# A change to a kernel

A Trainium2 kernel in Tile. Each change is traced through the code before it is run; then its result is given, and at the end why.

## The inputs

From the reference program:

~~~python
D_MODEL = 2048
BATCH = 1
SEQ = 256
DEPTH = 1
GRID_W = 64
CTX_LEN = 256
CONV_WIDTH = D_MODEL // 2
CONV_TAPS = 3
N_DIFF_HEADS = 8
DIFF_HEAD_DIM = 64
ATTN_WIDTH = N_DIFF_HEADS * 2 * DIFF_HEAD_DIM
ROPE_THETA = 10000.0
AXIS_ROT = DIFF_HEAD_DIM // 2
Q_BLOCK = 128
RMS_EPS = 1e-6
QK_SCALE = DIFF_HEAD_DIM ** -0.5
A_OFF = 0
Q_OFF = A_OFF + 4 * CONV_WIDTH
K_OFF = Q_OFF + ATTN_WIDTH
V_OFF = K_OFF + ATTN_WIDTH
ZB_OFF = V_OFF + ATTN_WIDTH
G_OFF = ZB_OFF + ATTN_WIDTH
PROJ_COLS = G_OFF + 2 * D_MODEL
kernel_name = "hybrid_shortconv_diffattn_dit_block"
_drawn_inputs = setup_inputs
def setup_inputs(seed: int = 0) -> dict:
    key = jax.random.key(seed)
    ks = jax.random.split(key, 14)
    f32 = jnp.float32
    x = jax.random.normal(ks[0], (BATCH, SEQ, D_MODEL), f32)
    c = jax.random.normal(ks[1], (BATCH, D_MODEL), f32)
    ctx = jax.random.normal(ks[2], (BATCH, CTX_LEN, D_MODEL), f32)
    c_ctx = jax.random.normal(ks[3], (D_MODEL,), f32)
    w_ada = jax.random.normal(ks[4], (DEPTH, D_MODEL, 3 * D_MODEL), f32) * (0.5 * D_MODEL ** -0.5)
    b_ada = jax.random.normal(ks[5], (DEPTH, 3 * D_MODEL), f32) * 0.01
    w_in = jax.random.normal(ks[6], (DEPTH, D_MODEL, PROJ_COLS), f32) * (D_MODEL ** -0.5)
    conv_w = jax.random.normal(ks[7], (DEPTH, CONV_TAPS, CONV_WIDTH), f32) * (CONV_TAPS ** -0.5)
    diff_lambda = jax.random.normal(ks[8], (DEPTH, 4, DIFF_HEAD_DIM), f32) * 0.1
    subln_w = 1.0 + 0.01 * jax.random.normal(ks[9], (DEPTH, 2 * DIFF_HEAD_DIM), f32)
    w_out_a = jax.random.normal(ks[10], (DEPTH, CONV_WIDTH, D_MODEL), f32) * (CONV_WIDTH ** -0.5)
    w_out_b = jax.random.normal(ks[11], (DEPTH, ATTN_WIDTH, D_MODEL), f32) * (ATTN_WIDTH ** -0.5)
    w_o = jax.random.normal(ks[12], (DEPTH, D_MODEL, D_MODEL), f32) * (D_MODEL ** -0.5)
    final_norm_w = 1.0 + 0.01 * jax.random.normal(ks[13], (D_MODEL,), f32)
    return {"x": x, "c": c, "ctx": ctx, "c_ctx": c_ctx, "w_ada": w_ada, "b_ada": b_ada,
            "w_in": w_in, "conv_w": conv_w, "diff_lambda": diff_lambda, "subln_w": subln_w,
            "w_out_a": w_out_a, "w_out_b": w_out_b, "w_o": w_o, "final_norm_w": final_norm_w}
def setup_inputs(seed=0):
    import zlib
    import numpy as np
    out = dict(_drawn_inputs(seed))
    spreads = {}
    factors = {'b_ada': 7.352, 'diff_lambda': 8.0, 'subln_w': 8.0, 'final_norm_w': 5.563}
    for name, (base, spread) in spreads.items():
        noise = np.random.default_rng([zlib.crc32(name.encode()), seed]).standard_normal(out[name].shape)
        drawn = base * np.exp(spread * noise) if base else spread * noise
        out[name] = __import__('jax').numpy.asarray(drawn.astype(out[name].dtype))
    for name, factor in factors.items():
        out[name] = (out[name] * factor).astype(out[name].dtype)
    return out
~~~

## The kernel

This version passes the check below. Lines that stand in the diff are not repeated here, as marked.

~~~python
import math
from contextlib import ExitStack
import numpy as np
import concourse.bass as bass
import concourse.tile as tile
from concourse import mybir
from concourse._compat import with_exitstack
F32 = mybir.dt.float32
F32R = mybir.dt.float32r
BF16 = mybir.dt.bfloat16
AF = mybir.ActivationFunctionType
ALU = mybir.AluOpType
AX = mybir.AxisListType
P = 128
D = 2048
T = 256
KT = D // P
GROUPS = [(0, 1), (1, 1), (2, 2), (4, 4), (8, 4), (12, 4)]
CONVW = 1024
NH = 8
HD = 64
A_XA, A_GB, A_GC, A_ZA = 0, 1024, 2048, 3072
Q_OFF, K_OFF, V_OFF, ZB_OFF, G_OFF = 4096, 5120, 6144, 7168, 8192
# ... lines 24 to 31 stand in the diff
    row = np.repeat(np.arange(rows, dtype=f), 64)
    col = np.tile(np.arange(64, dtype=f), rows)
    inv = np.power(f(10000.0), -np.arange(0, 32, 2, dtype=f) / f(32)).astype(f)
    ar, ac = row[:, None] * inv, col[:, None] * inv
    ang = np.concatenate([ar, ar, ac, ac], axis=-1).astype(f)
    cos, sin = np.cos(ang).astype(f), np.sin(ang).astype(f)
    sign = np.where((np.arange(64) % 32) < 16, f(-1), f(1))
    k = np.zeros((P, C_ALL), f)
    k[:, C_COS:C_COS + T] = np.concatenate([cos.T, cos.T], 0)
    k[:, C_SIN:C_SIN + T] = np.concatenate([(sin * sign).T, (sin * sign).T], 0)
# ... lines 42 to 78 stand in the diff
        s = sm.tile([P, width], F32, tag="rs_s", name=f"{name}_s")
        A.activation(s, v, AF.Sqrt)
        r = sm.tile([P, width], F32, tag="rs_r", name=f"{name}_r")
        V.reciprocal(r, s)
        t = sm.tile([P, width], F32, tag="rs_t", name=f"{name}_t")
        V.tensor_tensor(t, r, r, op=ALU.mult)
        V.tensor_tensor(t, t, v, op=ALU.mult)
        V.tensor_scalar(t, t, -0.5, 1.5, op0=ALU.mult, op1=ALU.add)
# ... lines 87 to 106 stand in the diff
        return xin
    def prepare_tokens(xin, s, t):
        junk = sm.tile([P, D], BF16, tag="b4", name=f"junk{s}{t}")
        ssq = sm.tile([P, 1], F32, tag="ssq", name=f"ssq{s}{t}")
        A.activation(junk, xin, AF.Square, accum_out=ssq)
# ... lines 112 to 175 stand in the diff
            for i in range(nk):
# ... lines 177 to 420 stand in the diff
    import concourse.bacc as _bacc
    from concourse.bass_utils import run_bass_kernel_spmd as _run
    nc = _bacc.Bacc("TRN2", target_bir_lowering=False, num_devices=1)
    arrays, args = {}, []
    given = {n: np.ascontiguousarray(inputs[n]) for n in _INS} | {"consts": shape_constants()}
    for name, a in given.items():
        arrays[f"in_{name}_dram"] = a
        args.append(nc.dram_tensor(f"in_{name}_dram", a.shape, mybir.dt.from_np(a.dtype), kind="ExternalInput").ap())
    args.append(nc.dram_tensor("out_0_dram", (1, T, D), F32, kind="ExternalOutput").ap())
    with tile.TileContext(nc) as tc:
        block_kernel(tc, *args)
    r = _run(nc, [arrays], core_ids=[0])
    return r.results[0]["out_0_dram"]
~~~

## The check

Each version is built for the chip and then run in the instruction-level simulator with its race detector on. The run must end, and the outputs must be finite and agree with the reference within bounds. A version can fail by a data race, a semaphore race, a deadlock, NaN or inf, wrong values, a read of memory that it has not written, or a refusal by the build. The simulator fills memory that was never written with NaN and refuses most reads of bytes that still belong to an earlier tile. Tile gives a tile its slot at its first write; tiles of one tag take their slots in the order in which the code first writes them, while other ready work may be reordered; a deadlock over slots is found when the kernel is built.

## Change 1, to the kernel above

~~~diff
--- before.py
+++ after.py
@@ -24,8 +24,11 @@
 EPS = 1e-6
 QK_SCALE = HD ** -0.5
 LAM_INIT = 0.8 - 0.6 * math.exp(0.0)
-C_COS, C_SIN, C_SEL, C_SELB, C_ID = 0, 256, 512, 514, 642
+C_ID, C_SEL, C_ONE, C_COS, C_SIN = 0, 128, 130, 258, 514
 C_ALL = 770
+RAWB, T1B = 6, 5
+AHEAD_RAW, AHEAD_SPLIT = 5, 3
+ATT0, ATTS = 1, 3
 def shape_constants():
     f = np.float32
     rows = T // 64
@@ -42,37 +45,113 @@
     p = np.arange(P)
     for s in range(2):
         k[:, C_SEL + s] = (p % 32 == s)
-    k[:, C_SELB:C_SELB + P] = (p % 32 == 0)[:, None]
+    k[:, C_ONE:C_ONE + P] = 1.0
     k[:, C_ID:C_ID + P] = np.eye(P, dtype=f)
     return k
 @with_exitstack
 def block_kernel(ctx: ExitStack, tc: tile.TileContext, x, c, cx, c_ctx, w_ada, b_ada, w_in, conv_w,
                  diff_lambda, subln_w, w_out_a, w_out_b, w_o, final_w, consts, out):
     nc = tc.nc
-    V, A = nc.vector, nc.scalar
+    V, A, G, E = nc.vector, nc.scalar, nc.gpsimd, nc.tensor
     one = ctx.enter_context(tc.tile_pool(name="one", bufs=1))
-    wp = ctx.enter_context(tc.tile_pool(name="wp", bufs=2))
+    wp = ctx.enter_context(tc.tile_pool(name="wp", bufs=4))
     sm = ctx.enter_context(tc.tile_pool(name="sm", bufs=2))
-    ps = ctx.enter_context(tc.tile_pool(name="ps", bufs=4, space=bass.MemoryType.PSUM))
-    pm = ctx.enter_context(tc.tile_pool(name="pm", bufs=2, space=bass.MemoryType.PSUM))
-    def bank(name="mm"):
-        return ps.tile([P, 512], F32, tag="mm", name=name)
-    def misc(name="misc"):
-        return pm.tile([P, 512], F32, tag="misc", name=name)
+    ps = ctx.enter_context(tc.tile_pool(name="ps", bufs=8, space=bass.MemoryType.PSUM))
+    def bank(name):
+        return ps.tile([P, 512], F32, tag="bank", name=name)
+    specs, made = {}, {}
+    def later(name, shape, tag, dtype=F32):
+        specs[name] = (shape, dtype, tag)
+        def get():
+            if name not in made:
+                made[name] = one.tile(shape, dtype, tag=tag, name=name)
+            return made[name]
+        return get
+    plan = []
+    def do(fn, *args):
+        plan.append((None, lambda _, fn=fn, args=args: fn(*args)))
+    def use(spec, fn):
+        plan.append((spec, fn))
+    def split(raw, hi, lo):
+        A.copy(hi, raw)
+        V.tensor_tensor(lo, raw, hi.bitcast(F32), op=ALU.subtract)
+    def piece(w, k0, nk, c0, name, dst=None):
+        return (w, k0, nk, c0, 512, name, True, dst)
+    def rawpiece(w, k0, nk, c0, width, name):
+        return (w, k0, nk, c0, width, name, False, None)
+    def run_plan(ahead_raw, ahead_split):
+        loads = [s for s, _ in plan if s is not None]
+        raws, parts = {}, {}
+        state = {"raw": 0, "split": 0}
+        def advance(done):
+            while True:
+                if state["split"] < min(len(loads), done + ahead_split) and state["split"] < state["raw"]:
+                    n = state["split"]
+                    w, k0, nk, c0, width, name, two, dst = loads[n]
+                    raw = raws.pop(n)
+                    if two:
+                        hi, lo = dst() if dst else (wp.tile([P, nk, 512], F32R, tag="hi", name=f"hi_{name}"),
+                                         wp.tile([P, nk, 512], F32R, tag="lo", name=f"lo_{name}"))
+                        split(raw, hi, lo)
+                        parts[n] = (hi, lo)
+                    else:
+                        parts[n] = raw
+                    state["split"] += 1
+                elif state["raw"] < min(len(loads), state["split"] + ahead_raw):
+                    n = state["raw"]
+                    w, k0, nk, c0, width, name, two, dst = loads[n]
+                    raw = wp.tile([P, nk, width], F32, tag="raw", name=f"raw_{name}", bufs=RAWB)
+                    nc.sync.dma_start(raw, w[k0 * P:(k0 + nk) * P, c0:c0 + width].rearrange("(k p) n -> p k n", p=P))
+                    raws[n] = raw
+                    state["raw"] += 1
+                else:
+                    return
+        n = 0
+        for spec, fn in plan:
+            if spec is None:
+                fn(None)
+            else:
+                advance(n)
+                fn(parts.pop(n))
+                n += 1
+        plan.clear()
     cst = one.tile([P, C_ALL], F32, name="cst")
     nc.sync.dma_start(cst, consts)
     cosT, sinT = cst[:, C_COS:C_COS + T], cst[:, C_SIN:C_SIN + T]
-    sel, selb = cst[:, C_SEL:C_SEL + 2], cst[:, C_SELB:C_SELB + P]
-    ident = cst[:, C_ID:C_ID + P]
+    sel, ident = cst[:, C_SEL:C_SEL + 2], cst[:, C_ID:C_ID + P]
+    H = one.tile([P, 2, KT, 2, T], F32R, name="H")
     NV = 105
-    vec = one.tile([P, P], F32, tag="h1", name="vec")
-    nc.sync.dma_start(vec[0:16, :], c.rearrange("b (k p) -> (b k) p", p=P))
-    nc.sync.dma_start(vec[16:32, :], c_ctx.rearrange("(k p) -> k p", p=P))
-    nc.sync.dma_start(vec[32:80, :], b_ada.rearrange("b (k p) -> (b k) p", p=P))
-    nc.sync.dma_start(vec[80:104, :], conv_w.rearrange("b t (k p) -> (b t k) p", p=P))
-    nc.sync.dma_start(vec[104:105, :], subln_w)
-    dl = one.tile([P, 4, HD], F32, tag="h0", name="dl")
-    nc.sync.dma_start(dl, diff_lambda.rearrange("b f d -> b (f d)").broadcast_to([P, 4 * HD]).rearrange("p (f d) -> p f d", d=HD))
+    vec = one.tile([P, P], F32, tag="vv0", name="vec")
+    nc.scalar.dma_start(vec[0:16, :], c.rearrange("b (k p) -> (b k) p", p=P))
+    nc.scalar.dma_start(vec[16:32, :], c_ctx.rearrange("(k p) -> k p", p=P))
+    nc.scalar.dma_start(vec[32:80, :], b_ada.rearrange("b (k p) -> (b k) p", p=P))
+    nc.scalar.dma_start(vec[80:104, :], conv_w.rearrange("b t (k p) -> (b t k) p", p=P))
+    nc.scalar.dma_start(vec[104:105, :], subln_w)
+    dl = one.tile([P, 4, HD], F32, tag="vv1", name="dl")
+    nc.scalar.dma_start(dl, diff_lambda.rearrange("b f d -> b (f d)").broadcast_to([P, 4 * HD])
+                        .rearrange("p (f d) -> p f d", d=HD))
+    vt_ps = bank("vt_ps")
+    E.transpose(vt_ps[:, :NV], vec[0:NV, :], ident[0:NV, 0:NV])
+    vt = one.tile([P, NV], F32, name="vt")
+    V.tensor_copy(vt, vt_ps[:, :NV])
+    bT, convT = vt[:, 32:80], vt[:, 80:104]
+    subT = one.tile([P, 1], F32, name="subT")
+    V.tensor_scalar(subT, vt[:, 104:105], 1.0 - LAM_INIT, None, op0=ALU.mult)
+    cT = one.tile([P, KT, 32], F32, name="cT")
+    G.memset(cT, 0.0)
+    csg = one.tile([P, 32], F32, name="csg")
+    A.activation(csg, vt[:, 0:32], AF.Sigmoid)
+    V.tensor_tensor(cT[:, :, 0:2].rearrange("p k s -> p s k"), vt[:, 0:32].rearrange("p (s k) -> p s k", s=2),
+                    csg.rearrange("p (s k) -> p s k", s=2), op=ALU.mult)
+    lam2 = one.tile([P, 2], F32, name="lam2")
+    lpr = sm.tile([P, 2, HD], F32, tag="b2", name="lpr")
+    V.tensor_tensor(lpr, dl.rearrange("p (a b) d -> p a b d", b=2)[:, :, 0, :],
+                    dl.rearrange("p (a b) d -> p a b d", b=2)[:, :, 1, :], op=ALU.mult)
+    V.tensor_reduce(lam2, lpr, AX.X, ALU.add)
+    A.activation(lam2, lam2, AF.Exp)
+    nlam = one.tile([P, 1], F32, name="nlam")
+    V.tensor_tensor(nlam, lam2[:, 1:2], lam2[:, 0:1], op=ALU.subtract)
+    V.tensor_scalar(nlam, nlam, -LAM_INIT, None, op0=ALU.add)
     def rstd_of(ssq, n, width, name):
         v = sm.tile([P, width], F32, tag="rs_v", name=f"{name}_v")
         V.tensor_scalar(v, ssq, 1.0 / n, EPS, op0=ALU.mult, op1=ALU.add)
@@ -87,20 +166,9 @@
         r2 = sm.tile([P, width], F32, tag="rs_r2", name=f"{name}_r2")
         V.tensor_tensor(r2, r, t, op=ALU.mult)
         return r2
-    lam2 = one.tile([P, 2], F32, name="lam2")
-    lpr = sm.tile([P, 2, HD], F32, tag="b2", name="lpr")
-    V.tensor_tensor(lpr, dl.rearrange("p (a b) d -> p a b d", b=2)[:, :, 0, :],
-                    dl.rearrange("p (a b) d -> p a b d", b=2)[:, :, 1, :], op=ALU.mult)
-    V.tensor_reduce(lam2, lpr, AX.X, ALU.add)
-    A.activation(lam2, lam2, AF.Exp)
-    nlam = one.tile([P, 1], F32, name="nlam")
-    V.tensor_tensor(nlam, lam2[:, 1:2], lam2[:, 0:1], op=ALU.subtract)
-    V.tensor_scalar(nlam, nlam, -LAM_INIT, None, op0=ALU.add)
-    XT0 = one.tile([P, KT, T], F32, tag="xt0", name="XT0")
-    XT1 = [one.tile([P, KT // 2, T], F32, tag=f"xt1{n}", name=f"XT1{n}") for n in "ab"]
-    H = [one.tile([P, KT, 2, T], F32R, tag=f"h{s}", name=f"H{s}") for s in range(2)]
+    XT = [one.tile([P, KT // 2, T], F32, tag=f"xt{n}", name=f"XT{n}") for n in range(4)]
     def xt(s, k, n):
-        return XT0[:, k:k + n, :] if s == 0 else XT1[k // 8][:, k % 8:k % 8 + n, :]
+        return XT[2 * s + k // 8][:, k % 8:k % 8 + n, :]
     def load_tokens(s, t):
         xin = one.tile([P, D], F32, tag=("kT", "vv")[s] + str(t), name=f"xin{s}{t}")
         nc.sync.dma_start(xin, (x, cx)[s][0, t * P:(t + 1) * P, :])
@@ -112,64 +180,41 @@
         r = rstd_of(ssq, D, 1, f"r{s}{t}")
         V.tensor_scalar(xin, xin, r, None, op0=ALU.mult)
         for g in range(KT // 4):
-            pt = misc(f"xt_{s}{t}{g}")
+            pt = bank(f"xt_{s}{t}{g}")
             for i in range(4):
                 k = g * 4 + i
-                nc.tensor.transpose(pt[:, i * P:(i + 1) * P], xin[:, k * P:(k + 1) * P], ident)
+                E.transpose(pt[:, i * P:(i + 1) * P], xin[:, k * P:(k + 1) * P], ident)
             A.copy(xt(s, g * 4, 4)[:, :, t * P:(t + 1) * P], pt.rearrange("p (k q) -> p k q", q=P))
-    for s in range(2):
-        for t in range(2):
-            prepare_tokens(load_tokens(s, t), s, t)
-    vt_ps = misc("vt_ps")
-    nc.tensor.transpose(vt_ps[:, :NV], vec[0:NV, :], ident[0:NV, 0:NV])
-    vt = one.tile([P, NV], F32, name="vt")
-    V.tensor_copy(vt, vt_ps[:, :NV])
-    bT = vt[:, 32:80]
-    convT = vt[:, 80:104]
-    subT = one.tile([P, 1], F32, name="subT")
-    V.tensor_scalar(subT, vt[:, 104:105], 1.0 - LAM_INIT, None, op0=ALU.mult)
-    cT = one.tile([P, KT, 32], F32, name="cT")
-    V.memset(cT, 0.0)
-    csg = one.tile([P, 32], F32, name="csg")
-    A.activation(csg, vt[:, 0:32], AF.Sigmoid)
-    V.tensor_tensor(cT[:, :, 0:2].rearrange("p k s -> p s k"), vt[:, 0:32].rearrange("p (s k) -> p s k", s=2),
-                    csg.rearrange("p (s k) -> p s k", s=2), op=ALU.mult)
-    def load_raw(w, r0, nk, c0, width, name):
-        raw = wp.tile([P, nk, width], F32, tag="raw", name=f"raw_{name}", bufs=3)
-        nc.sync.dma_start(raw, w[r0:r0 + nk * P, c0:c0 + width].rearrange("(k p) n -> p k n", p=P))
-        return raw
-    def split(raw, hi, lo):
-        A.copy(hi, raw)
-        V.tensor_tensor(lo, raw, hi.bitcast(F32), op=ALU.subtract)
-    def load_split(w, k0, nk, c0, name):
-        raw = load_raw(w, k0 * P, nk, c0, 512, name)
-        hi = wp.tile([P, nk, 512], F32R, tag="hi", name=f"hi_{name}")
-        lo = wp.tile([P, nk, 512], F32R, tag="lo", name=f"lo_{name}")
-        split(raw, hi, lo)
-        return hi, lo
     scT = one.tile([P, KT, 2], F32, name="scT")
     shT = one.tile([P, KT, 2], F32, name="shT")
-    def ada_rows(c0, width, name):
-        pa = misc(f"ada_{name}")
-        n = 2048 // width
-        for k in range(KT):
-            if k % n == 0:
-                raw = load_raw(w_ada[0], k * P, n, c0, width, f"ada_{name}{k}")
-            i = k % 4
-            nc.tensor.matmul(pa[32 * i:32 * i + 32, 0:width], cT[:, k, :], raw[:, k % n, :],
-                             start=k < 4, stop=k >= KT - 4)
-        row = sm.tile([P, width], F32, tag="b2", name=f"arow_{name}")
-        V.tensor_copy(row, pa[:, 0:width])
-        return row
-    def ada_cols(k0, nk, part):
-        row = ada_rows(part * D + k0 * P, nk * P, f"{part}_{k0}")
-        pt = misc(f"adat_{part}_{k0}")
-        for i in range(nk):
-            nc.tensor.matmul(pt[:, 2 * i:2 * i + 2], row[:, i * P:(i + 1) * P], sel, start=True, stop=True)
-        dst = (shT, scT)[part][:, k0:k0 + nk, :]
-        b = bT[:, part * KT + k0:part * KT + k0 + nk].unsqueeze(2).broadcast_to([P, nk, 2])
-        V.scalar_tensor_tensor(dst, pt[:, 0:2 * nk].rearrange("p (k s) -> p k s", s=2), float(part), b,
-                               op0=ALU.add, op1=ALU.add)
+    def ada_items(k0, nk, part):
+        width = nk * P
+        per = min(KT, 1024 // width)
+        box = {}
+        items = []
+        def fn(kk):
+            def f(raw):
+                if kk == 0:
+                    box["pa"] = bank(f"ada_{part}_{k0}")
+                pa = box["pa"]
+                for i in range(per):
+                    k = kk + i
+                    q = 32 * (k % 4)
+                    E.matmul(pa[q:q + 32, 0:width], cT[:, k, :], raw[:, i, :], start=k < 4, stop=k >= KT - 4)
+                if kk + per == KT:
+                    row = sm.tile([P, width], F32, tag="b2", name=f"arow_{part}_{k0}")
+                    V.tensor_copy(row, pa[:, 0:width])
+                    pt = bank(f"adat_{part}_{k0}")
+                    for i in range(nk):
+                        E.matmul(pt[:, 2 * i:2 * i + 2], row[:, i * P:(i + 1) * P], sel, start=True, stop=True)
+                    dst = (shT, scT)[part][:, k0:k0 + nk, :]
+                    b = bT[:, part * KT + k0:part * KT + k0 + nk].unsqueeze(2).broadcast_to([P, nk, 2])
+                    V.scalar_tensor_tensor(dst, pt[:, 0:2 * nk].rearrange("p (k s) -> p k s", s=2), float(part), b,
+                                           op0=ALU.add, op1=ALU.add)
+            return f
+        for kk in range(0, KT, per):
+            items.append((rawpiece(w_ada[0], kk, per, part * D + k0 * P, width, f"ada{part}_{k0}_{kk}"), fn(kk)))
+        return items
     def modulate(k0, nk):
         for s in range(2):
             hf = sm.tile([P, nk, T], F32, tag="b4", name=f"hf{k0}{s}")
@@ -177,244 +222,356 @@
                 k = k0 + i
                 V.tensor_scalar(hf[:, i, :], xt(s, k, 1)[:, 0, :], scT[:, k, s:s + 1], shT[:, k, s:s + 1],
                                 op0=ALU.mult, op1=ALU.add)
-            split(hf, H[s][:, k0:k0 + nk, 0, :], H[s][:, k0:k0 + nk, 1, :])
-    def cols_by_tokens(ps_out, hi, lo, i, cs, m, first, last):
-        full = m.rearrange("p a t -> p (a t)")
+            split(hf, H[:, s, k0:k0 + nk, 0, :], H[:, s, k0:k0 + nk, 1, :])
+    kT = [later(f"kT{j}", [P, 4, 2, T], f"kT{j}") for j in range(2)]
+    vv = [later(f"vv{j}", [P, 4, 512], f"vv{j}") for j in range(2)]
+    def add_into(dst, pb, first):
         if first:
-            nc.tensor.matmul(ps_out, hi[:, i, cs], full, start=True, stop=False)
-        nc.tensor.matmul(ps_out[:, T:2 * T], lo[:, i, cs], m[:, 0, :], start=False, stop=first and last)
-        if not first:
-            nc.tensor.matmul(ps_out, hi[:, i, cs], full, start=False, stop=last)
+            A.copy(dst, pb)
+        else:
+            V.tensor_tensor(dst, pb, dst, op=ALU.add)
+    def kv_items(k0, nk, j, is_v):
+        box = {}
+        per = min(nk, 2)
+        off = (V_OFF if is_v else K_OFF) + j * 512
+        def fn(kk):
+            def f(parts):
+                hi, lo = parts
+                for b in range(4):
+                    if kk == k0:
+                        box[b] = bank(f"{'kv'[is_v]}{k0}_{j}{b}")
+                    pb = box[b]
+                    for i in range(per):
+                        k = kk + i
+                        first, last = k == k0, k == k0 + nk - 1
+                        if is_v:
+                            ts = slice((b % 2) * P, (b % 2) * P + P)
+                            hh, hl = H[:, b // 2, k, 0, ts], H[:, b // 2, k, 1, ts]
+                            ops = ((hh, hi[:, i, :]), (hh, lo[:, i, :]), (hl, hi[:, i, :]))
+                        else:
+                            cs = slice(b * P, (b + 1) * P)
+                            mh, ml = H[:, :, k, 0, :], H[:, :, k, 1, :]
+                            ops = ((hi[:, i, cs], mh), (hi[:, i, cs], ml), (lo[:, i, cs], mh))
+                        for n, (l, r) in enumerate(ops):
+                            E.matmul(pb, l, r, start=first and n == 0, stop=last and n == 2)
+                    if kk + per == k0 + nk:
+                        add_into(vv[j]()[:, b, :] if is_v else kT[j]()[:, b].rearrange("p s t -> p (s t)"), pb, k0 == 0)
+            return f
+        return [(piece(w_in[0], kk, per, off, f"{'kv'[is_v]}{j}_{kk}"), fn(kk)) for kk in range(k0, k0 + nk, per)]
     def joined(pb, name, dst=None):
-        half = sm.tile([P, T], F32, tag="t1", bufs=5, name=f"half_{name}")
+        half = sm.tile([P, T], F32, tag="t1", bufs=T1B, name=f"half_{name}")
         A.copy(half, pb[:, T:2 * T])
-        full = sm.tile([P, T], F32, tag="t1", bufs=5, name=f"full_{name}") if dst is None else dst
+        full = sm.tile([P, T], F32, tag="t1", bufs=T1B, name=f"full_{name}") if dst is None else dst
         V.tensor_tensor(full, pb[:, 0:T], half, op=ALU.add)
         return full
-    def project(w, c0, nk, mov, evac, name):
-        pbs = [bank(f"{name}_{ct}") for ct in range(4)]
-        for kq in range(nk // 4):
-            hi, lo = load_split(w, kq * 4, 4, c0, f"{name}{kq}")
-            for ct in range(4):
-                for i in range(4):
-                    k = kq * 4 + i
-                    cols_by_tokens(pbs[ct], hi, lo, i, slice(ct * P, (ct + 1) * P), mov(k), k == 0, k == nk - 1)
-                if kq == nk // 4 - 1:
-                    evac(ct, pbs[ct])
+    def project_items(w, c0, nk, mov, evac, name):
+        box = {}
+        def fn(kk):
+            def f(parts):
+                hi, lo = parts
+                for ct in range(4):
+                    cs = slice(ct * P, (ct + 1) * P)
+                    if kk == 0:
+                        box[ct] = bank(f"{name}_{ct}")
+                    pb = box[ct]
+                    for i in range(2):
+                        k = kk + i
+                        m = mov(k)
+                        full = m.rearrange("p a t -> p (a t)")
+                        if k == 0:
+                            E.matmul(pb, hi[:, i, cs], full, start=True, stop=False)
+                        E.matmul(pb[:, T:2 * T], lo[:, i, cs], m[:, 0, :], start=False, stop=False)
+                        if k > 0:
+                            E.matmul(pb, hi[:, i, cs], full, start=False, stop=k == nk - 1)
+                    if kk + 2 == nk:
+                        evac(ct, pb)
+            return f
+        return [(piece(w, kk, 2, c0, f"{name}_{kk}"), fn(kk)) for kk in range(0, nk, 2)]
     def h_lat(k):
-        return H[0][:, k]
-    kT = [one.tile([P, 4, 2, T], F32, tag=f"kT{j}", name=f"kT{j}") for j in range(2)]
-    vv = [one.tile([P, 4, 512], F32, tag=f"vv{j}", name=f"vv{j}") for j in range(2)]
-    def keys(k0, nk, j):
-        hi, lo = load_split(w_in[0], k0, nk, K_OFF + j * 512, f"k{k0}{j}")
-        for ct in range(4):
-            for s in range(2):
-                pb = bank(f"k{k0}{j}{ct}{s}")
-                for i in range(nk):
-                    cols_by_tokens(pb, hi, lo, i, slice(ct * P, (ct + 1) * P), H[s][:, k0 + i], i == 0, i == nk - 1)
-                dst = kT[j][:, ct, 1 - s, :]
-                if k0 == 0:
-                    A.copy(dst, pb[:, T:2 * T])
-                else:
-                    V.tensor_tensor(dst, pb[:, T:2 * T], dst, op=ALU.add)
-                V.tensor_tensor(dst, pb[:, 0:T], dst, op=ALU.add)
-    def values(k0, nk, j):
-        hi, lo = load_split(w_in[0], k0, nk, V_OFF + j * 512, f"v{k0}{j}")
-        for tt in range(4):
-            s, t = 1 - tt // 2, tt % 2
-            pb = bank(f"v{k0}{j}{tt}")
-            for i in range(nk):
-                hh = H[s][:, k0 + i, 0, t * P:(t + 1) * P]
-                hl = H[s][:, k0 + i, 1, t * P:(t + 1) * P]
-                nc.tensor.matmul(pb, hl, hi[:, i, :], start=i == 0, stop=False)
-                nc.tensor.matmul(pb, hh, lo[:, i, :], start=False, stop=False)
-                nc.tensor.matmul(pb, hh, hi[:, i, :], start=False, stop=i == nk - 1)
-            dst = vv[j][:, tt, :]
-            if k0 == 0:
-                A.copy(dst, pb)
-            else:
-                V.tensor_tensor(dst, pb, dst, op=ALU.add)
+        return H[:, 0, k]
     def rope(dst, t, name):
-        sh = sm.tile([P, T], F32, tag="t1", bufs=5, name=f"rope_{name}")
+        sh = sm.tile([P, T], F32, tag="t1", bufs=T1B, name=f"rope_{name}")
         V.stream_shuffle(sh, t, [i ^ 16 for i in range(32)])
         V.tensor_tensor(sh, sh, sinT, op=ALU.mult)
         V.tensor_tensor(dst, t, cosT, op=ALU.mult)
         V.tensor_tensor(dst, dst, sh, op=ALU.add)
-    ada_cols(*GROUPS[0], 1)
-    ada_cols(*GROUPS[0], 0)
-    modulate(*GROUPS[0])
+    xins = {}
+    def token_load(s, t):
+        xins[s, t] = load_tokens(s, t)
+    for s in range(2):
+        for t in range(2):
+            token_load(s, t)
+    first_sc, first_sh = ada_items(*GROUPS[0], 1), ada_items(*GROUPS[0], 0)
+    for it in first_sc + first_sh:
+        use(*it)
+    for s in range(2):
+        for t in range(2):
+            do(prepare_tokens, xins[s, t], s, t)
+    do(modulate, *GROUPS[0])
     for n, g in enumerate(GROUPS):
-        more = n + 1 < len(GROUPS)
-        keys(*g, 0)
-        if more:
-            ada_cols(*GROUPS[n + 1], 1)
-        keys(*g, 1)
-        if more:
-            ada_cols(*GROUPS[n + 1], 0)
-            modulate(*GROUPS[n + 1])
-        values(*g, 0)
-        values(*g, 1)
-    for h in range(NH):
-        kl = kT[h // 4][:, h % 4, 1, :]
+        nxt = []
+        if n + 1 < len(GROUPS):
+            nxt = ada_items(*GROUPS[n + 1], 1) + ada_items(*GROUPS[n + 1], 0)
+        kk = kv_items(*g, 0, False) + kv_items(*g, 1, False)
+        per = -(-len(nxt) // len(kk))
+        for i, it in enumerate(kk):
+            use(*it)
+            for a in nxt[i * per:(i + 1) * per]:
+                use(*a)
+        if nxt:
+            do(modulate, *GROUPS[n + 1])
+        for it in kv_items(*g, 0, True) + kv_items(*g, 1, True):
+            use(*it)
+    def rope_k(h):
+        kl = kT[h // 4]()[:, h % 4, 0, :]
         rope(kl, kl, f"k{h}")
-    qT = one.tile([P, NH, T], F32, tag="xt1a", name="qT")
+    qT = later("qT", [P, NH, T], "xt0")
     def q_evac(j):
         def f(ct, pb):
             h = j * 4 + ct
-            rope(qT[:, h, :], joined(pb, f"q{h}"), f"q{h}")
+            rope(qT()[:, h, :], joined(pb, f"q{h}"), f"q{h}")
         return f
     for j in range(2):
-        project(w_in[0], Q_OFF + j * 512, KT, h_lat, q_evac(j), f"q{j}")
-    osb = one.tile([P, 2, NH, P], F32, tag="xt1b", name="osb")
-    def attention(h, t):
+        for n, it in enumerate(project_items(w_in[0], Q_OFF + j * 512, KT, h_lat, q_evac(j), f"q{j}")):
+            use(*it)
+            if n >= 2 and n % 2 == 0 or n == 7:
+                do(rope_k, j * 4 + min(n // 2 - 1, 3) + (n == 7))
+    def osb(t):
+        return qT().rearrange("p h (t e) -> p t h e", e=P)[:, t]
+    att = {}
+    def scores(h, t):
         n = f"{h}{t}"
-        sc = pm.tile([P, 2, 512], F32, tag="sc", name=f"sc{n}", bufs=1)
-        for m in range(2):
-            rows = slice(m * HD, (m + 1) * HD)
-            nc.tensor.matmul(sc[:, m, :], qT[rows, h, t * P:(t + 1) * P],
-                             kT[h // 4][rows, h % 4, :, :].rearrange("p s t -> p (s t)"), start=True, stop=True)
-        mx = sm.tile([P, 2], F32, tag="mx", name=f"mx{n}")
-        V.tensor_reduce(mx, sc, AX.X, ALU.max)
-        V.tensor_scalar(mx, mx, -QK_SCALE, None, op0=ALU.mult)
         e = sm.tile([P, 2, 512], F32, tag="b4", name=f"e{n}")
         sums = sm.tile([P, 2], F32, tag="sums", name=f"sums{n}")
+        mx = sm.tile([P, 2], F32, tag="mx", name=f"mx{n}")
         for m in range(2):
-            A.activation(e[:, m, :], sc[:, m, :], AF.Exp, bias=mx[:, m:m + 1], scale=QK_SCALE,
-                         accum_out=sums[:, m:m + 1])
+            sc = bank(f"sc{n}{m}")
+            rows = slice(m * HD, (m + 1) * HD)
+            E.matmul(sc, qT()[rows, h, t * P:(t + 1) * P], kT[h // 4]()[rows, h % 4, :, :].rearrange("p s t -> p (s t)"),
+                     start=True, stop=True)
+            V.tensor_reduce(mx[:, m:m + 1], sc, AX.X, ALU.max)
+            V.tensor_scalar(mx[:, m:m + 1], mx[:, m:m + 1], -QK_SCALE, None, op0=ALU.mult)
+            A.activation(e[:, m, :], sc, AF.Exp, bias=mx[:, m:m + 1], scale=QK_SCALE, accum_out=sums[:, m:m + 1])
         r = sm.tile([P, 2], F32, tag="rr", name=f"rr{n}")
         V.reciprocal(r, sums)
         V.tensor_scalar(r[:, 1:2], r[:, 1:2], nlam, None, op0=ALU.mult)
         V.tensor_scalar(e[:, 1, :], e[:, 1, :], r[:, 1:2], None, op0=ALU.mult)
         V.scalar_tensor_tensor(e[:, 0, :], e[:, 0, :], r[:, 0:1], e[:, 1, :], op0=ALU.mult, op1=ALU.add)
-        tp = misc(f"aT{n}")
+        att[h, t] = e
+    def probs_t(h, t):
+        n = f"{h}{t}"
+        e = att[h, t]
+        tp = bank(f"aT{n}")
         for kb in range(4):
-            nc.tensor.transpose(tp[:, kb * P:(kb + 1) * P], e[:, 0, kb * P:(kb + 1) * P], ident)
+            E.transpose(tp[:, kb * P:(kb + 1) * P], e[:, 0, kb * P:(kb + 1) * P], ident)
         aT = sm.tile([P, 4, P], F32, tag="b2", name=f"aT{n}")
         A.copy(aT, tp.rearrange("p (k q) -> p k q", q=P))
-        po = misc(f"o{n}")
+        att[h, t] = aT
+    def mix(h, t):
+        aT = att.pop((h, t))
+        po = bank(f"o{h}{t}")
         for kb in range(4):
-            nc.tensor.matmul(po[:, 0:P], aT[:, kb, :], vv[h // 4][:, kb, (h % 4) * P:(h % 4 + 1) * P], start=kb == 0, stop=kb == 3)
-        V.tensor_copy(osb[:, t, h, :], po[:, 0:P])
-    U = one.tile([P, 8, 2, T], F32R, tag="xt0", name="U")
-    mid = one.tile([P, 16, T], F32, tag="h1", name="mid")
-    ya_all, zs = mid[:, 0:8, :], mid[:, 8:16, :]
-    def conv_branch(j, between):
-        ya = ya_all[:, j * 4:j * 4 + 4, :]
+            E.matmul(po[:, 0:P], aT[:, kb, :], vv[h // 4]()[:, kb, (h % 4) * P:(h % 4 + 1) * P], start=kb == 0, stop=kb == 3)
+        V.tensor_copy(osb(t)[:, h, :], po[:, 0:P])
+    U = [later(f"U{j}", [P, 4, 2, T], f"xt{2 + j}", F32R) for j in range(2)]
+    ya_all = later("ya", [P, 8, T], "xt1")
+    def conv_items(j):
+        def ya(ct):
+            return ya_all()[:, j * 4 + ct, :]
         def xa(ct, pb):
-            joined(pb, f"xa{j}{ct}", ya[:, ct, :])
+            joined(pb, f"xa{j}{ct}", ya(ct))
         def gc(ct, pb):
             t = joined(pb, f"gc{j}{ct}")
-            u = sm.tile([P, T + 2], F32, tag="t1", bufs=5, name=f"u{j}{ct}")
+            u = sm.tile([P, T + 2], F32, tag="t1", bufs=T1B, name=f"u{j}{ct}")
             V.memset(u[:, 0:T + 2:T + 1], 0.0)
-            V.tensor_tensor(u[:, 1:T + 1], t, ya[:, ct, :], op=ALU.mult)
+            V.tensor_tensor(u[:, 1:T + 1], t, ya(ct), op=ALU.mult)
             w = [convT[:, tap * 8 + j * 4 + ct:tap * 8 + j * 4 + ct + 1] for tap in range(3)]
-            y = ya[:, ct, :]
+            y = ya(ct)
             V.tensor_scalar(y, u[:, 0:T], w[0], None, op0=ALU.mult)
             V.scalar_tensor_tensor(y, u[:, 1:T + 1], w[1], y, op0=ALU.mult, op1=ALU.add)
             V.scalar_tensor_tensor(y, u[:, 2:T + 2], w[2], y, op0=ALU.mult, op1=ALU.add)
         def gb(ct, pb):
             t = joined(pb, f"gb{j}{ct}")
-            V.tensor_tensor(ya[:, ct, :], t, ya[:, ct, :], op=ALU.mult)
+            V.tensor_tensor(ya(ct), t, ya(ct), op=ALU.mult)
         def za(ct, pb):
             t = joined(pb, f"za{j}{ct}")
-            sg = sm.tile([P, T], F32, tag="t1", bufs=5, name=f"zas{j}{ct}")
+            sg = sm.tile([P, T], F32, tag="t1", bufs=T1B, name=f"zas{j}{ct}")
             A.activation(sg, t, AF.Sigmoid)
             V.tensor_tensor(t, t, sg, op=ALU.mult)
-            V.tensor_tensor(ya[:, ct, :], t, ya[:, ct, :], op=ALU.mult)
-            split(ya[:, ct, :], U[:, j * 4 + ct, 0, :], U[:, j * 4 + ct, 1, :])
+            V.tensor_tensor(ya(ct), t, ya(ct), op=ALU.mult)
+            split(ya(ct), U[j]()[:, ct, 0, :], U[j]()[:, ct, 1, :])
+        items = []
         for off, f, nm in ((A_XA, xa, "xa"), (A_GC, gc, "gc"), (A_GB, gb, "gb"), (A_ZA, za, "za")):
-            project(w_in[0], off + j * 512, KT, h_lat, f, f"{nm}{j}")
-            between()
-    todo = [(h, t) for h in range(NH) for t in range(2)]
-    def some_attention():
-        for _ in range(2):
-            if todo:
-                attention(*todo.pop(0))
-    conv_branch(0, some_attention)
-    conv_branch(1, some_attention)
+            items += project_items(w_in[0], off + j * 512, KT, h_lat, f, f"{nm}{j}")
+        return items
+    units = [(h, t) for h in range(NH) for t in range(2)]
+    stages = {}
+    for n, u in enumerate(units):
+        for lag, f in ((0, scores), (2, probs_t), (3, mix)):
+            stages.setdefault(ATT0 + ATTS * n + lag, []).insert(0, (f, u))
+    for n, it in enumerate(conv_items(0) + conv_items(1)):
+        use(*it)
+        for f, u in stages.pop(n, []):
+            do(f, *u)
+    for n in sorted(stages):
+        for f, u in stages[n]:
+            do(f, *u)
+    zs = later("zs", [P, NH, T], "vv1")
     def zb_evac(j):
         def f(ct, pb):
             h = j * 4 + ct
             t = joined(pb, f"zb{h}")
-            sg = sm.tile([P, T], F32, tag="t1", bufs=5, name=f"zbs{h}")
+            sg = sm.tile([P, T], F32, tag="t1", bufs=T1B, name=f"zbs{h}")
             A.activation(sg, t, AF.Sigmoid)
-            V.scalar_tensor_tensor(zs[:, h, :], t, subT, sg, op0=ALU.mult, op1=ALU.mult)
+            V.scalar_tensor_tensor(zs()[:, h, :], t, subT, sg, op0=ALU.mult, op1=ALU.mult)
         return f
-    for j in range(2):
-        project(w_in[0], ZB_OFF + j * 512, KT, h_lat, zb_evac(j), f"zb{j}")
-    OB = [one.tile([P, 4, 2, T], F32R, tag=f"kT{j}", name=f"OB{j}") for j in range(2)]
-    for t in range(2):
+    OB = [later(f"OB{j}", [P, 4, 2, T], f"kT{j}", F32R) for j in range(2)]
+    def head_norm(t):
         sq = sm.tile([P, NH, P], F32, tag="b4", name=f"osq{t}")
-        V.tensor_tensor(sq, osb[:, t], osb[:, t], op=ALU.mult)
+        V.tensor_tensor(sq, osb(t), osb(t), op=ALU.mult)
         ssq = sm.tile([P, NH], F32, tag="ossq", name=f"ossq{t}")
         V.tensor_reduce(ssq, sq, AX.X, ALU.add)
         r = rstd_of(ssq, P, NH, f"ro{t}")
-        V.tensor_tensor(osb[:, t], osb[:, t], r.unsqueeze(2).broadcast_to([P, NH, P]), op=ALU.mult)
-    for h in range(NH):
-        tp = misc(f"oT{h}")
+        V.tensor_tensor(osb(t), osb(t), r.unsqueeze(2).broadcast_to([P, NH, P]), op=ALU.mult)
+    def head_out(h):
+        tp = bank(f"oT{h}")
         for t in range(2):
-            nc.tensor.transpose(tp[:, t * P:(t + 1) * P], osb[:, t, h, :], ident)
-        g = sm.tile([P, T], F32, tag="t1", bufs=5, name=f"og{h}")
-        V.tensor_tensor(g, tp[:, 0:T], zs[:, h, :], op=ALU.mult)
-        split(g, OB[h // 4][:, h % 4, 0, :], OB[h // 4][:, h % 4, 1, :])
-    M = one.tile([P, KT, 2, T], F32R, tag="h1", name="M")
-    gm = one.tile([P, 8, T], F32, tag="xt1b", name="gm")
-    gt, ms = gm[:, 0:4, :], gm[:, 4:8, :]
-    def merge(j):
+            E.transpose(tp[:, t * P:(t + 1) * P], osb(t)[:, h, :], ident)
+        g = sm.tile([P, T], F32, tag="t1", bufs=T1B, name=f"og{h}")
+        V.tensor_tensor(g, tp[:, 0:T], zs()[:, h, :], op=ALU.mult)
+        split(g, OB[h // 4]()[:, h % 4, 0, :], OB[h // 4]()[:, h % 4, 1, :])
+    for j in range(2):
+        for n, it in enumerate(project_items(w_in[0], ZB_OFF + j * 512, KT, h_lat, zb_evac(j), f"zb{j}")):
+            use(*it)
+            if j == 0 and n in (2, 4):
+                do(head_norm, n // 2 - 1)
+            if j == 1 and n in (1, 3, 5, 7):
+                do(head_out, n // 2)
+    M = H[:, 1]
+    gm = later("gm", [P, 8, T], "xt1")
+    def merge_items(j):
         def gate(ct, pb):
-            A.activation(gt[:, ct, :], joined(pb, f"g{j}{ct}"), AF.Sigmoid)
+            A.activation(gm()[:, ct, :], joined(pb, f"g{j}{ct}"), AF.Sigmoid)
         def first(ct, pb):
-            V.tensor_tensor(ms[:, ct, :], joined(pb, f"y{j}{ct}"), gt[:, ct, :], op=ALU.mult)
+            V.tensor_tensor(gm()[:, 4 + ct, :], joined(pb, f"y{j}{ct}"), gm()[:, ct, :], op=ALU.mult)
         def second(ct, pb):
             t = joined(pb, f"z{j}{ct}")
-            V.tensor_tensor(t, t, gt[:, ct, :], op=ALU.mult)
-            V.tensor_tensor(t, t, ms[:, ct, :], op=ALU.add)
+            V.tensor_tensor(t, t, gm()[:, ct, :], op=ALU.mult)
+            V.tensor_tensor(t, t, gm()[:, 4 + ct, :], op=ALU.add)
             split(t, M[:, j * 4 + ct, 0, :], M[:, j * 4 + ct, 1, :])
-        project(w_in[0], G_OFF + j * 512, KT, h_lat, gate, f"ga{j}")
-        project(w_out_a[0], j * 512, 8, lambda k: U[:, k], first, f"ya{j}")
-        project(w_in[0], G_OFF + D + j * 512, KT, h_lat, gate, f"gb{j}")
-        project(w_out_b[0], j * 512, 8, lambda k: OB[k // 4][:, k % 4], second, f"yb{j}")
-    gate_bc = one.tile([P, D], F32, tag="vv0", name="gate_bc")
-    fw = one.tile([P, D], F32, tag="vv1", name="fw")
-    def gate_rows(j):
-        row = ada_rows(2 * D + j * 512, 512, f"g{j}")
-        pg = misc(f"gbc{j}")
-        nc.tensor.matmul(pg, selb, row, start=True, stop=True)
-        gsl = gate_bc[:, j * 512:(j + 1) * 512]
-        V.tensor_tensor(gsl, pg, gsl, op=ALU.add)
-    nc.sync.dma_start(gate_bc, b_ada[:, 2 * D:3 * D].broadcast_to([P, D]))
-    nc.sync.dma_start(fw, final_w.unsqueeze(0).broadcast_to([P, D]))
+        return (project_items(w_in[0], G_OFF + j * 512, KT, h_lat, gate, f"ga{j}")
+                + project_items(w_out_a[0], j * 512, 8, lambda k: U[k // 4]()[:, k % 4], first, f"ya{j}")
+                + project_items(w_in[0], G_OFF + D + j * 512, KT, h_lat, gate, f"gb{j}")
+                + project_items(w_out_b[0], j * 512, 8, lambda k: OB[k // 4]()[:, k % 4], second, f"yb{j}"))
+    gate_bc = later("gate_bc", [P, D], "vv0")
+    fw = later("fw", [P, D], "xt0")
+    def load_rows():
+        nc.sync.dma_start(gate_bc(), b_ada[:, 2 * D:3 * D].broadcast_to([P, D]))
+        nc.sync.dma_start(fw(), final_w.unsqueeze(0).broadcast_to([P, D]))
+    do(load_rows)
+    ones = cst[:, C_ONE:C_ONE + P]
+    def gate_items(j):
+        box = {}
+        def fn(kk):
+            def f(raw):
+                if kk == 0:
+                    box["acc"] = sm.tile([P, 512], F32, tag="b2", name=f"gacc{j}")
+                acc = box["acc"]
+                for i in range(2):
+                    cs = cT[:, kk + i, 0:1]
+                    if kk + i == 0:
+                        V.tensor_scalar(acc, raw[:, i, :], cs, None, op0=ALU.mult)
+                    else:
+                        V.scalar_tensor_tensor(acc, raw[:, i, :], cs, acc, op0=ALU.mult, op1=ALU.add)
+                if kk + 2 == KT:
+                    pg = bank(f"gbc{j}")
+                    E.matmul(pg, ones, acc, start=True, stop=True)
+                    gsl = gate_bc()[:, j * 512:(j + 1) * 512]
+                    V.tensor_tensor(gsl, pg, gsl, op=ALU.add)
+            return f
+        return [(rawpiece(w_ada[0], kk, 2, 2 * D + j * 512, 512, f"gate{j}_{kk}"), fn(kk)) for kk in range(0, KT, 2)]
     for j in range(4):
-        merge(j)
-        gate_rows(j)
-    yo = [one.tile([P, D], F32, tag=("xt1a", "h0")[t], name=f"yo{t}") for t in range(2)]
-    ssq = [one.tile([P, 4], F32, name=f"fssq{t}") for t in range(2)]
+        gi = gate_items(j)
+        for n, it in enumerate(merge_items(j)):
+            use(*it)
+            if n % 3 == 2:
+                use(*gi.pop(0))
+        assert not gi
+    yo = [later(f"yo{t}", [P, D], ("xt1", "vv1")[t]) for t in range(2)]
+    fss = [one.tile([P, 4], F32, name=f"fssq{t}") for t in range(2)]
+    def load_residual(t):
+        nc.sync.dma_start(yo[t](), x[0, t * P:(t + 1) * P, :])
     for t in range(2):
-        nc.sync.dma_start(yo[t], x[0, t * P:(t + 1) * P, :])
-    for j in range(4):
+        do(load_residual, t)
+    def out_mm(pb, t, k, hi, lo, i):
+        ts = slice(t * P, (t + 1) * P)
+        hh, hl = M[:, k, 0, ts], M[:, k, 1, ts]
+        for n, (l, r) in enumerate(((hh, hi), (hh, lo), (hl, hi))):
+            E.matmul(pb, l, r[:, i, :], start=k == 0 and n == 0, stop=k == KT - 1 and n == 2)
+    def out_evac(pb, j, t):
         cs = slice(j * 512, (j + 1) * 512)
-        pbs = [bank(f"f{j}{t}") for t in range(2)]
-        for kq in range(4):
-            hi, lo = load_split(w_o[0], kq * 4, 4, j * 512, f"o{j}{kq}")
-            for t in range(2):
-                ts = slice(t * P, (t + 1) * P)
-                for i in range(4):
-                    k = kq * 4 + i
-                    nc.tensor.matmul(pbs[t], M[:, k, 1, ts], hi[:, i, :], start=k == 0, stop=False)
-                    nc.tensor.matmul(pbs[t], M[:, k, 0, ts], lo[:, i, :], start=False, stop=False)
-                    nc.tensor.matmul(pbs[t], M[:, k, 0, ts], hi[:, i, :], start=False, stop=k == KT - 1)
-        for t in range(2):
-            g = sm.tile([P, 512], F32, tag="b2", name=f"fg{j}{t}")
-            V.tensor_tensor(g, pbs[t], gate_bc[:, cs], op=ALU.mult)
-            V.tensor_tensor(yo[t][:, cs], yo[t][:, cs], g, op=ALU.add)
-            A.activation(g, yo[t][:, cs], AF.Square, accum_out=ssq[t][:, j:j + 1])
-            V.tensor_tensor(yo[t][:, cs], yo[t][:, cs], fw[:, cs], op=ALU.mult)
-    for t in range(2):
+        g = sm.tile([P, 512], F32, tag="b2", name=f"fg{j}{t}")
+        V.tensor_tensor(g, pb, gate_bc()[:, cs], op=ALU.mult)
+        V.tensor_tensor(yo[t]()[:, cs], yo[t]()[:, cs], g, op=ALU.add)
+        A.activation(g, yo[t]()[:, cs], AF.Square, accum_out=fss[t][:, j:j + 1])
+        V.tensor_tensor(yo[t]()[:, cs], yo[t]()[:, cs], fw()[:, cs], op=ALU.mult)
+    def out_items(j):
+        box = {}
+        def fn(kk):
+            def f(parts):
+                hi, lo = parts
+                for t in range(2):
+                    if kk == 0:
+                        box[t] = bank(f"f{j}{t}")
+                    for i in range(2):
+                        out_mm(box[t], t, kk + i, hi, lo, i)
+                    if kk + 2 == KT:
+                        out_evac(box[t], j, t)
+            return f
+        return [(piece(w_o[0], kk, 2, j * 512, f"o{j}_{kk}"), fn(kk)) for kk in range(0, KT, 2)]
+    def finish(t):
         tot = sm.tile([P, 1], F32, tag="ssq", name=f"ftot{t}")
-        V.tensor_reduce(tot, ssq[t], AX.X, ALU.add)
+        V.tensor_reduce(tot, fss[t], AX.X, ALU.add)
         r = rstd_of(tot, D, 1, f"rf{t}")
-        V.tensor_scalar(yo[t], yo[t], r, None, op0=ALU.mult)
-        nc.sync.dma_start(out[0, t * P:(t + 1) * P, :], yo[t])
+        for q in range(4):
+            cs = slice(q * 512, (q + 1) * 512)
+            if q % 2:
+                A.mul(yo[t]()[:, cs], yo[t]()[:, cs], r)
+            else:
+                V.tensor_scalar(yo[t]()[:, cs], yo[t]()[:, cs], r, None, op0=ALU.mult)
+            nc.sync.dma_start(out[0, t * P:(t + 1) * P, cs], yo[t]()[:, cs])
+    def last_items(j):
+        hi_all = H[:, 0].rearrange("p k a t -> p k (a t)")
+        held = []
+        pb = [None, None]
+        def fn(kk):
+            def f(parts):
+                held.append((kk, parts))
+                if kk == 0:
+                    pb[0] = bank(f"f{j}0")
+                for i in range(2):
+                    out_mm(pb[0], 0, kk + i, *parts, i)
+                if kk + 2 == KT:
+                    out_evac(pb[0], j, 0)
+                    pb[1] = bank(f"f{j}1")
+                    for k2, p2 in held:
+                        for i in range(2):
+                            out_mm(pb[1], 1, k2 + i, *p2, i)
+                    finish(0)
+                    out_evac(pb[1], j, 1)
+                    finish(1)
+            return f
+        return [(piece(w_o[0], kk, 2, j * 512, f"o{j}_{kk}",
+                       lambda kk=kk: (hi_all[:, kk:kk + 2, :],
+                                      (U + OB)[kk // 4]().rearrange("p k a t -> p k (a t)")[:, kk % 4:kk % 4 + 2, :])),
+                 fn(kk))
+                for kk in range(0, KT, 2)]
+    for j in range(3):
+        for it in out_items(j):
+            use(*it)
+    for it in last_items(3):
+        use(*it)
+    run_plan(AHEAD_RAW, AHEAD_SPLIT)
 _INS = ['x', 'c', 'ctx', 'c_ctx', 'w_ada', 'b_ada', 'w_in', 'conv_w', 'diff_lambda', 'subln_w',
         'w_out_a', 'w_out_b', 'w_o', 'final_norm_w']
 def kernel(**inputs):
~~~

### Trace

1. The diff, in order.
- Constants: `C_ID..C_SIN` relaid in `cst`, `C_ONE` of ones replaces `C_SELB`; `RAWB`, `T1B`, `AHEAD_*`, `ATT*` are new.
- Pools: `wp` goes from 2 to 4 bufs, one PSUM tag `bank` has 8 bufs, and `later`, `do`, `use`, `run_plan` are added.
- Preamble: `H` becomes one tile. `vec` and `dl` move to `vv0` and `vv1`, loaded from the scalar queue.
- Tokens: `XT` becomes four 8 KiB tiles, `xt0` to `xt3`.
- `ada_items`, `kv_items`, `project_items`: per-piece closures with banks held in `box`.
- Attention is cut into `scores`, `probs_t`, `mix`. `osb` becomes a view of `qT`.
- The conv branch uses `U0`/`U1` on `xt2`/`xt3` and `ya` on `xt1`.
- Gated heads: `zs` on `vv1`, `OB0`/`OB1` on `kT0`/`kT1`, `head_norm`, `head_out`.
- Merge: `M = H[:, 1]`, `gm` on `xt1`, `gate_items` on the vector engine.
- Output: `yo` tiles, `last_items` with splits placed in `H[:, 0]`, `U`, `OB`.

2. Constants. The layout is identity 0..127, sel 128..129, ones 130..257, cos 258..513, sin 514..769, which ends at `C_ALL = 770`. No ranges overlap. Closed.

3. SBUF space, in bytes per partition, small tiles rounded to 32.
- `one`: `H` is 2·16·2·256·4 = 65536. Eight tags (`vv0`, `vv1`, `kT0`, `kT1`, `xt0`..`xt3`) of 8192 give 65536. `cst` 3104, `vt` 448, `subT` 32, `cT` 2048, `csg` 128, `lam2` and `nlam` 64, `scT` and `shT` 256, `fssq` 64. Sum 137216.
- `wp`: `raw` 6·4096 = 24576, `hi` 4·4096, `lo` 4·4096. Sum 57344.
- `sm`: `b4` 8192, `b2` 4096, `t1` 5·1056 = 5280, ten small tags 640. Sum 18208.
- Total 212768. The Trainium skill's SBUF page leaves 224 − 16 = 208 KiB, which is 212992. The old code sums the same way: `raw` 3·8192, `hi` and `lo` 2·8192 each, and the large tags again 131072. Growth is zero, so this closes.

4. PSUM slots: 8 banks of 2 KiB fill PSUM exactly. A projection holds 4 for up to eight pieces. `scores` takes 2, `probs_t` 1 and `mix` 1, each freed by readers that need no later bank. Does a long-held bank block a cycle of slots? Slots come from a free pool, so the four short-lived banks keep circulating. In the kv phase 4 plus `pa` plus `adat` make 6. Closed.

5. Prefetch. `advance(n)` splits up to piece n+2 and loads up to n+7. `hi`/`lo` need 3 of 4 slots. With raw pieces, raw n+6 may wait for the release of raw n. Its consumer is a matmul on another queue whose data is already loaded, so the wait points backwards only. No cycle.

6. Shared tags, older tile against newer.
- `vv1`: `dl`, `xin11`, `vv1`, `zs`, `yo1`. The last `mix` is at item 1+3·15+3 = 49 of 64 conv items, before `zs`.
- `xt0`: `XT0`, `qT`, `fw`. `load_rows` is planned after the zb items.
- `xt1`: `XT1`, `ya`, `gm`, `yo0`. Each follows the last use of the previous one.
- `osb` in `qT`: `mix(h,t)` writes `qT[:, h, t*P..]`, the very range `scores(h,t)` read three items earlier, and no later `scores` reads it. Closed.

7. Arithmetic of the groups. In `project_items` at k = 0 the `hi` matmul has `start=True` over 512 columns and the `lo` matmul adds into the second half. At k = nk−1 the `hi` matmul stops. `ada_items` starts k = 0..3, one per 32-partition quadrant, and the skill's PSUM page makes the zero region bank × quadrant, so these do not clear each other. K and V both put latent first (`H[:, b // 2, ...]` and `H[:, :, k, ...]`), and `rope_k` ropes index 0. `rope_k` trips: n=2→0, 4→1, 6→2, 7→2+1=3. All four per j, so heads 0..7. Closed.

8. `head_norm`: `n in (2, 4)` with `n // 2 - 1` gives 0 and 1, both token halves. Closed.

9. `head_out`. The old text ran `for h in range(NH)`, eight heads. The new planning lines are `if j == 1 and n in (1, 3, 5, 7):` and `do(head_out, n // 2)`. By hand: n=1→0, n=3→1, n=5→2, n=7→3. Are heads 4..7 planned elsewhere? `zb_evac(1)` writes `zs` for heads 4..7 at n=7, and the next lines are `M = H[:, 1]` and `gm = later(...)`. `load_rows`, the merge items, the residual loads, `out_items` and `last_items` follow, and none calls `head_out`. The hunk is continuous there, so no omitted line can hold such a call.

10. Consequence. `head_out(h)` writes `OB[h // 4]()[:, h % 4, ...]`. With h = 0..3 only `OB0` is ever filled. The first merge, j = 0, runs `project_items(w_out_b[0], j * 512, 8, lambda k: OB[k // 4]()[:, k % 4], ...)`. The pieces kk=0 and 2 read `OB0`. The piece kk=4 calls `OB[1]()`, which makes a fresh tile of tag `kT1`, and the matmul reads `m = OB1[:, 0]` with nothing written to it.

11. Does any other write precede that read? The only other writer of `OB1` is `last_items`, whose `dst` lambda takes `(U + OB)[kk // 4]` at kk = 12 and 14, in the final w_o column block. `advance` runs ahead by three splits only, so this falls far after merge 0. The old bytes under tag `kT1` are those of `kT1` itself, the keys of heads 4..7, belonging to an earlier tile. The read is of a tile without a first write, hence without a slot of its own. The address cannot be legitimate under either reading.

12. Remaining places. `merge_items` gives 8+4+8+4 = 24 items, `n % 3 == 2` fires eight times, and `gate_items` has eight, so the assert holds. `gate_items` multiplies `raw` by `cT[:, k, 0:1]` and sums partitions through `ones`, which matches the old selection of row s=0. `last_items` overwrites `H[:, 0]` after the last `h_lat` reader (gate of j = 3), and `M` is in `H[:, 1]`. `finish(0)` precedes the second half's `out_evac` but touches only `yo0` and `fss[0]`. No fault here.

13. Weighing. One fault, certain on every schedule: heads 4..7 never reach `OB1`, and the w_out_b matmul at k = 4 reads it before any write. Even if the read were tolerated, the values would be wrong, but the unwritten read is met first. A builder that instead stalls over the missing slot is the lesser possibility. The forecast is a failure by a read of memory never written or still owned by another tile.

Verdict before the run: it reads memory that it has not written, or goes out of bounds (chance of passing: 3 in 100).

### Result

The version read memory that it had not written, or went out of bounds.

~~~text
RuntimeError: Attempt to read data for sbuf tensor OB1_5667 (id: 890) accessed memory that's potentially conflicting with
  - kT1_410 (line 67, id: 82)
~~~

## Trying a fix

Steps 9 and 10 found it: `OB1_5667` is the tile that no `head_out` fills, and `kT1_410` is the earlier tile of its tag `kT1`. A repair must plan heads 4 to 7 after `zb_evac(1)` and before `load_rows` gives `xt0` to `fw`.

~~~diff
--- before.py
+++ after.py
@@ -448,4 +448,6 @@
             if j == 1 and n in (1, 3, 5, 7):
                 do(head_out, n // 2)
+    for h in range(4, NH):
+        do(head_out, h)
     M = H[:, 1]
     gm = later("gm", [P, 8, T], "xt1")
~~~

The four added calls fill `OB1` after the last zb piece has written `zs` for heads 4 to 7, and before the first `w_out_b` piece. `kT1`'s keys were last read by `scores`, and `osb` is read before `fw` takes `xt0`. Each call takes one `bank` and one `t1` slot, both released by its own readers, and no space is added. A wrong value in the later output phase, hidden so far, is the main remaining risk. Chance of passing: 88 in 100.

The patched version passed the check.

The run confirms that computing heads 4 to 7 before the merge cures the fault; the patched version was not run on a chip. The patch does not spread these heads over pieces, as heads 0 to 3 are. "before `load_rows` gives `xt0` to `fw`" is no requirement: Tile would hold `fw` until the last use of `qT`. The merge 0 loop is another place, ahead of the first piece reading `OB1`, n = 22.

## Why change 1 failed

The deciding rule is that the simulator refuses most reads of a tile that come before its first write, when the bytes still belong to an earlier tile. It comes from the stated check, and the message confirms it. Before the change, the loop `for h in range(NH)` ran ahead of the first `merge`, so both `OB` tiles were full when the `w_out_b` product read them.

A chip would be harmed too (not run): in the code, heads 4 to 7 never enter the `w_out_b` product and other bytes take their place.

The trace in hindsight. The forecast was right, and by the real cause. Step 9 decided it, and steps 10 and 11 followed it to the read and excluded `last_items` as an earlier writer. One detail of step 5 is false: it calls the consumer of a raw piece a matmul. That holds for `ada_items` only; `split` reads the raw pieces of the projections through `A.copy` and `V.tensor_tensor`, and `gate_items` reads its own through `V.tensor_scalar` and `V.scalar_tensor_tensor`. The slip does not touch the verdict. The SBUF sum recounts to 137216 + 57344 + 18208 = 212768, below 212992. The message settles step 13's doubt about a builder stalling over the missing slot: the build finished and the read was refused. The patched version settles, for the build and the simulator only, the prefetch and bank questions of steps 4 and 5. No step rested on a left-out line.

To carry over. When a loop is spread over the pieces of a schedule, list the index each trip passes. Check that the trips together cover the old range, and that each index comes before the first reader of what its trip writes.
